# A change to a kernel

A Trainium2 kernel in raw Bass. Each change is traced through the code before it is run; then its result is given, and at the end why.

## The inputs

From the reference program:

~~~python
D_MODEL = 1024
BATCH = 1
SEQ = 256
DEPTH = 2
CTX_LEN = 256
GRID_W = 64
N_MIXERS = 4
ALPHA = (2 * DEPTH) ** 0.25
BETA = (8 * DEPTH) ** -0.25
LN_EPS = 1e-5
ATT_HEADS = 8
ATT_HEAD_DIM = D_MODEL // (2 * ATT_HEADS)
ROPE_THETA = 10000.0
Q_BLOCK = 128
POOL_WINDOWS = (2, 4, 8, 16)
POOL_GROUP = D_MODEL // len(POOL_WINDOWS)
FFT_GROUPS = 4
FFT_GROUP = D_MODEL // FFT_GROUPS
HY_BANDS = 16
HY_EMB = 2 * HY_BANDS + 1
HY_FILTER_HIDDEN = 64
HY_TARGET = 1e-2
HY_FAST = 0.3
HY_SLOW = 1.5
N_EXPERTS = 16
N_GROUPS = 4
EXPERTS_PER_GROUP = N_EXPERTS // N_GROUPS
TOP_K = 2
D_EXPERT = 1024
MOE_BLOCK = 256
kernel_name = "hybrid_diffusion_interleaved_moe_trunk"
_drawn_inputs = setup_inputs
def setup_inputs(seed: int = 0) -> dict:
    key = jax.random.key(seed)
    ks = list(jax.random.split(key, 40))
    f32 = jnp.float32
    def nrm(i, shape, s):
        return jax.random.normal(ks[i], shape, f32) * s
    nA, nB, nC, nD = n_layers_of(0), n_layers_of(1), n_layers_of(2), n_layers_of(3)
    D = D_MODEL
    return {
        "x": nrm(0, (BATCH, SEQ, D), 1.0),
        "c": nrm(1, (BATCH, D), 1.0),
        "ctx": nrm(2, (BATCH, CTX_LEN, D), 1.0),
        "c_ctx": nrm(3, (D,), 1.0),
        "mod_w": nrm(4, (DEPTH, D, 6 * D), 0.3 * D ** -0.5),
        "mod_b": nrm(5, (DEPTH, 6 * D), 0.02),
        "ln_g": 1.0 + nrm(6, (DEPTH, 2, D), 0.02),
        "ln_b": nrm(7, (DEPTH, 2, D), 0.02),
        "attn_wqkv": nrm(8, (nA, D, 3 * D), D ** -0.5),
        "attn_wo": nrm(9, (nA, D, D), BETA * D ** -0.5),
        "attn_lam": nrm(10, (nA, 4, ATT_HEAD_DIM), 0.1),
        "attn_subln": 1.0 + nrm(11, (nA, 2 * ATT_HEAD_DIM), 0.02),
        "pool_w": nrm(12, (nB, len(POOL_WINDOWS), POOL_GROUP, POOL_GROUP), BETA * POOL_GROUP ** -0.5),
        "pool_scale": 1.0 + nrm(13, (nB, D), 0.02),
        "fnet_w": nrm(14, (nC, D, D), BETA * D ** -0.5),
        "fnet_b": nrm(15, (nC, D), 0.02),
        "hy_win": nrm(16, (nD, D, 3 * D), D ** -0.5),
        "hy_bin": nrm(17, (nD, 3 * D), 0.02),
        "hy_conv_w": nrm(18, (nD, 3, 3 * D), 3 ** -0.5),
        "hy_conv_b": nrm(19, (nD, 3 * D), 0.02),
        "hy_f1": nrm(20, (nD, HY_EMB, HY_FILTER_HIDDEN), HY_EMB ** -0.5),
        "hy_fb1": nrm(21, (nD, HY_FILTER_HIDDEN), 0.02),
        "hy_f2": nrm(22, (nD, HY_FILTER_HIDDEN, HY_FILTER_HIDDEN), HY_FILTER_HIDDEN ** -0.5),
        "hy_fb2": nrm(23, (nD, HY_FILTER_HIDDEN), 0.02),
        "hy_f3": nrm(24, (nD, HY_FILTER_HIDDEN, 2 * D), 0.02),
        "hy_freq": 1.0 + nrm(25, (nD, HY_FILTER_HIDDEN), 0.02),
        "hy_skip": nrm(26, (nD, D), 0.1),
        "hy_wo": nrm(27, (nD, D, D), BETA * D ** -0.5),
        "hy_bo": nrm(28, (nD, D), 0.02),
        "router_w": nrm(29, (D, N_EXPERTS), D ** -0.5),
        "router_b": nrm(30, (N_EXPERTS,), 0.01),
        "moe_wg": nrm(31, (DEPTH, N_EXPERTS, D, D_EXPERT), D ** -0.5),
        "moe_wu": nrm(32, (DEPTH, N_EXPERTS, D, D_EXPERT), D ** -0.5),
        "moe_wd": nrm(33, (DEPTH, N_EXPERTS, D_EXPERT, D), BETA * D_EXPERT ** -0.5),
    }
def setup_inputs(seed=0):
    import zlib
    import numpy as np
    out = dict(_drawn_inputs(seed))
    spreads = {}
    factors = {}
    for name, (base, spread) in spreads.items():
        noise = np.random.default_rng([zlib.crc32(name.encode()), seed]).standard_normal(out[name].shape)
        drawn = base * np.exp(spread * noise) if base else spread * noise
        out[name] = __import__('jax').numpy.asarray(drawn.astype(out[name].dtype))
    for name, factor in factors.items():
        out[name] = (out[name] * factor).astype(out[name].dtype)
    return out
~~~

## The kernel

This version passes the check below. Parts that the changes do not touch are left out, as marked.

~~~python
import math
from contextlib import ExitStack
import concourse.bass as bass
from concourse import mybir
F32 = mybir.dt.float32
I32 = mybir.dt.int32
ALU = mybir.AluOpType
ACT = mybir.ActivationFunctionType
AX = mybir.AxisListType.X
P = 128
D = 1024
KT = D // P
TOK = 256
TT = TOK // P
NB = 512
HALF = D // 2
HEADS, HD = 8, 64
HPJ = 4
KEYS = 2 * TOK
KEYT = KEYS // P
NE, NG, EG = 16, 4, 4
SLOTS = 64
DEPTH = 2
ALPHA = (2 * DEPTH) ** 0.25
EPS = 1e-5
LAM_INIT = 0.8 - 0.6 * math.exp(-0.3 * 0)
SCALE = HD ** -0.5
NMOD = 6 * D // NB
SH1, SC1, G1, SH2, SC2, G2 = range(6)
# ... lines 30 to 34 left out
PHASE_A = ([("mod", m) for m in (0, 2, 1, 3)]
# ... lines 36 to 38 left out
EARLY = {("mod", 0): (2, 1), ("mod", 2): (3, 1), ("k", 0): (0, 1), ("mod", 1): (1, 1), ("mod", 3): (6, 1),
         ("q", 0): (1, 2), ("v", 0): (0, 2), ("k", 1): (1, 3), ("q", 1): (0, 3), ("v", 1): (1, 4), ("wo", 0): (0, 4),
         ("wo", 1): (1, 5)}
FREED_BY = {("q", 0): ("mod", 1), ("v", 0): ("k", 0), ("k", 1): ("q", 0), ("q", 1): ("v", 0), ("v", 1): ("k", 1),
            ("wo", 0): ("q", 1), ("wo", 1): ("v", 1)}
SUMS = [(0, m) for m in range(4, NMOD)] + [(1, m) for m in range(NMOD)]
SUMS0 = NMOD - 4
# ... lines 46 to 51 stand in the diff
GROUPS = [(kind, j, t) for j in range(2) for kind, n in (("k", 4), ("q", 2), ("v", 4)) for t in range(n)]
EVAC, _n = [], {"dve": 0, "act": 0}
# ... lines 54 to 59 left out
STEPS = [(j, t, h) for j in range(2) for t in range(TT) for h in range(HPJ)]
NS = len(STEPS)
# ... lines 62 to 71 stand in the diff
C_PICK = C_ROW + 63
C_PLUS = C_PICK + NMOD + 16
C_LT = C_PLUS + 1
C_SUM = C_LT + EG * EG
C_EPS = C_SUM + NE
C_FLAT = C_EPS + 1
C_END = C_FLAT + 1
# ... lines 79 to 98 left out
    half = HD // 2
# ... lines 100 to 117 left out
def trunk(nc, x, c, ctx, c_ctx, mod_w, mod_b, ln_g, ln_b, attn_wqkv, attn_wo, attn_lam, attn_subln,
          pool_w, pool_scale, router_w, router_b, moe_wg, moe_wu, moe_wd, consts, rope, band, out):
    with ExitStack() as st:
# ... lines 121 to 123 left out
        def sem(name):
            if name not in sems:
                sems[name] = st.enter_context(nc.semaphore(name))
            return sems[name]
# ... lines 128 to 132 left out
        cst = sb("cst", C_END)
        rows = [sb(f"rows{i}", NB) for i in range(DEPTH)]
        modp = sb("modp", 2 * NB)
# ... lines 136 to 138 left out
        cols = sb("cols", 472 + 32 + 2)
        stat = sb("stat", 24)
        mv = sb("mv", 6 * TT)
        small = sb("small", 6 * 2 * NE)
# ... lines 143 to 148 left out
        rw = rwa[1]
        both = cols[:, 0:224].rearrange("p (s q m) -> p s q m", s=2, q=4)
        mcol = [both[:, :, :, 0:NMOD], cols[:, 224:320].rearrange("p (s q m) -> p s q m", s=2, q=4)]
        ncol = both[:, :, :, NMOD:]
        hcol = cols[:, 472:504].rearrange("p (w h q c) -> p w h q c", w=2, h=2, q=4)
        pcol = cols[:, 504:506]
        acol = [cols[:, 320 + 16 * n:336 + 16 * n].rearrange("p (s q h) -> p s q h", s=2, q=4) for n in range(3)]
        bcol = [cols[:, 368 + 16 * n:384 + 16 * n].rearrange("p (s q h) -> p s q h", s=2, q=4) for n in range(3)]
        xcol = cols[:, 416:464].rearrange("p (b n q h) -> p b n q h", b=2, n=3, q=4)
        flat = cols[:, 464:472]
        def one(a, k, s=0):
            return a[:, s, k % 4, k // 4:k // 4 + 1]
        def xone(b, n, k):
            return xcol[:, b, n, k % 4, k // 4:k // 4 + 1]
        def slot(s):
            return ring[:, s * UNIT:(s + 1) * UNIT]
# ... lines 165 to 171 left out
        sums = ([modp[:, i * NB:(i + 1) * NB] for i in range(2)] + [extra[:, i * NB:(i + 1) * NB] for i in range(2)]
                + [ring[:, e8 + 2 * D + i * NB:e8 + 2 * D + (i + 1) * NB] for i in range(4)])
# ... lines 174 to 176 left out
        small9 = ring[:, e9 + 2 * D:e9 + 3 * D]
        ybuf = ring[:, e9 + 3 * D:e9 + 4 * D]
        zbuf = [ring[:, e9:e9 + D], small9]
        pr = [work[:, b * 2 * NB:(b + 1) * 2 * NB].rearrange("p (n k) -> p n k", n=2) for b in range(2)]
        att = [tra[:, b * NB:(b + 1) * NB] for b in range(2)]
        aT = [tra[:, (2 + b) * NB:(3 + b) * NB] for b in range(2)]
        oT = [a.rearrange("p (k t) -> p k t", k=KT) for a in (ring[:, e8:e8 + D], tra[:, 0:D])]
# ... lines 184 to 186 left out
        cs = small9[:, 768:1024]
        mx = small[:, 0:4].rearrange("p (b n) -> p b n", b=2)
        nb = small[:, 4:8].rearrange("p (b n) -> p b n", b=2)
        sm = small[:, 8:12].rearrange("p (b n) -> p b n", b=2)
        rs = small[:, 12:16].rearrange("p (b n) -> p b n", b=2)
# ... lines 192 to 199 stand in the diff
        xT8 = work[:, :].rearrange("p (k t) -> p k t", k=KT)
        xg = [tra[:, b * D:(b + 1) * D].rearrange("p (k s) -> p k s", k=KT) for b in range(2)]
# ... lines 202 to 225 left out
            eng.wait_ge(sem("unit_used"), NA + v + 1)
        def early_used(eng, unit):
            eng.wait_ge(sem("unit_used"), A_POS[unit] + 1)
# ... lines 229 to 254 left out
        def further(eng, layer, chunk, body, first=None, end=None):
            eng.wait_ge(sem("routed"), layer + 1)
            chunks = eng.value_load(nchunk[0:1, 0:1], min_val=0, max_val=TOK // SLOTS - 1)
            with eng.If(chunks > 0):
# ... lines 259 to 264 left out
                        body(ci * NE + e, e)
                if end is not None:
# ... lines 267 to 272 stand in the diff
        @block.sync
        def _(sp):
            def load(dst, src, s):
                sp.dma_start(dst, src).then_inc(s, 16)
            load(crow[0:KT], c.rearrange("a (k p) -> (a k) p", p=P), sem("c_loaded"))
            load(crow[KT:2 * KT], c_ctx.rearrange("(k p) -> k p", p=P), sem("c_loaded"))
            load(cst[:, :], consts, sem("consts_loaded"))
            def load_early(unit):
                kind, i = unit
                if unit in FREED_BY:
                    early_used(sp, FREED_BY[unit])
                w, n = {"mod": (mod_w[0], i), "q": (attn_wqkv[0], i), "k": (attn_wqkv[0], 2 + i),
                        "v": (attn_wqkv[0], 4 + i), "wo": (attn_wo[0], i)}[kind]
# ... lines 286 to 298 stand in the diff
                    sp.wait_ge(sem("scores_done"), NS)
                elif v == 4:
                    sp.wait_ge(sem("pv_done"), NS)
                elif v == 5:
                    sp.wait_ge(sem("oT_done"), 2 * TT)
                elif v == 6:
                    sp.wait_ge(sem("mix_done"), 2)
                elif v == 7:
                    normed(sp, 0, 1)
                elif v < RING:
                    sp.wait_ge(sem("unit_used"), NA - RING + v + 1)
# ... lines 310 to 319 left out
            def further_loads(layer):
                def body(n, e):
                    used(sp, first_unit(layer, NE) - 1)
                    sp.wait_ge(sem(f"x{layer}_down"), n + 1)
                    for u in range(EU):
                        w = (moe_wg, moe_wu, moe_wd)[u // 2][layer]
                        src = w[bass.ds(e, 1), (u % 2) * HALF:(u % 2 + 1) * HALF, :].rearrange("e (p k) n -> p (e k) n", p=P)
                        load(slot(u).rearrange("p (k n) -> p k n", k=4), src, sem(f"x{layer}_loaded"))
                further(sp, layer, None, body, end=lambda: sp.wait_ge(sem("further_done"), layer + 1))
            for layer in range(DEPTH):
# ... lines 330 to 332 left out
                if layer == 0:
# ... lines 334 to 337 left out
                    load(slot(s)[:, 2048:2048 + TT * 4 * BAND], band, sem(f"ring_loaded_{s}"))
            for t in range(TT):
                for h in range(2):
                    sp.wait_ge(sem("out_ready"), 2 * t + h + 1)
                    load(out[0, t * P:(t + 1) * P, h * NB:(h + 1) * NB], xn[:, t * D + h * NB:t * D + (h + 1) * NB],
                         sem("stored"))
# ... lines 344 to 359 stand in the diff
                gate = joint[:, g * TOK:(g + 1) * TOK].unsqueeze(1).to_broadcast([P, 2, TOK])
                nc.gpsimd.tensor_tensor(pw[:, g], pw[:, g], gate, ALU.mult).then_inc(sem("pool_gated"), 1)
        @block.tensor
        def _(pe):
            mm = nc.tensor.matmul
            def bank(b, p0=0, p1=P, n0=0, n1=NB):
                return ps[p0:p1, b, n0:n1]
# ... lines 367 to 380 left out
            def turn_tokens(i):
                src = xn[:, i * D:(i + 1) * D] if i < TT else cin[:, i - TT, :]
                for b in range(2):
                    part = 2 * i + b
                    if part == 3:
                        pe.wait_ge(sem("cs_ready"), 2)
                    if part >= 4:
                        pe.wait_ge(sem("hT_copied"), part - 3)
                    turn_blocks(4 + part % 4, src[:, b * NB:(b + 1) * NB]).then_inc(sem("hT_done"), 1)
            def mod_parts(i):
# ... lines 391 to 396 left out
                last.then_inc(sem("unit_used"), 1)
            def mod_columns(i):
                m, bk = PHASE_A[i][1], (2, 3, 6, 7)[i]
                pe.wait_ge(sem("modp_copied"), i + 1)
                for q in range(4):
                    mm(bank(bk, 0, P, 2 * q, 2 * q + 2), sums[i % 2][:, q * P:q * P + P], cst[:, C_TWO:C_TWO + 2],
                       start=True, stop=False, skip_group_check=True)
                    last = mm(bank(bk, 0, P, 2 * q, 2 * q + 2), rows[0][:, q * P:q * P + P], pick(row_at(m), 2),
# ... lines 405 to 411 stand in the diff
                    n = BATCH * b + g
                    j = SUMS[n][1] // 4
                    last = mm(bank(7, 32 * g, 32 * g + 32), cst[:, C_ROW + 31 - j:C_ROW + 63 - j], sums[n % SUM_BUFS],
                              start=n < 4 or SUMS0 <= n < SUMS0 + 4, stop=True, skip_group_check=True)
                last.then_inc(sem("row_done"), 1)
# ... lines 417 to 431 left out
                ins.then_inc(sem("unit_used" if t == (1 if kind == "q" else 3) else "qkv_done"), 1)
# ... lines 433 to 479 left out
                    pe.wait_ge(sem("exp_done"), 2 * (s if s < 10 else s - 1))
# ... lines 481 to 485 left out
            def turn_probs(s):
                pe.wait_ge(sem("att_ready"), s + 1)
                if s:
                    pe.wait_ge(sem("aT_copied"), s)
                turn_blocks(4, att[s % 2]).then_inc(sem("aT_done"), 1)
            def values(s):
                j, t, h = STEPS[s]
                hh = HPJ * j + h
                pe.wait_ge(sem("aT_copied"), s + 1)
                out_of_psum(9 if j == 0 else 19)
                if s:
                    pe.wait_ge(sem("o_copied"), s)
                for k in range(KEYT):
                    last = mm(bank(5, 0, P, 0, P), aT[s % 2][:, k * P:k * P + P], vv[:, k, hh * P:hh * P + P],
                              start=(k == 0), stop=(k == KEYT - 1))
                last.then_inc(sem("pv_done"), 1)
            prev = 9
# ... lines 503 to 509 stand in the diff
                wo = early(("wo", h))
                pe.wait_ge(sem("oT_copied"), 2 * (t + 1))
# ... lines 512 to 524 stand in the diff
                before = [n for n in range(i) if JOB_BANK[n] == bk]
                if before:
                    pe.wait_ge(sem("job_out"), before[-1] + 1)
                what = JOBS[i]
# ... lines 529 to 541 stand in the diff
                    for h in range(2):
# ... lines 543 to 559 stand in the diff
                    prev = i
                if 10 + s in BATCH_AT:
# ... lines 562 to 574 stand in the diff
            pe.wait_ge(sem("aT_copied"), NS)
            pe.wait_ge(sem("o_copied"), NS)
# ... lines 577 to 583 stand in the diff
                    mm(bank(bk), ident, cst[:, 0:NB], start=True, stop=True, skip_group_check=True)
            def open_sums(t, k, start):
                to = bank(2 * t + k // 4)
                to = to.rearrange("p (f k) -> p k f", k=4) if start else to.rearrange("p (k f) -> p k f", k=4)
                return mm(to[:, k % 4, :], xT8[:, k, t * P:t * P + P], ident, start=start and k % 4 == 0, stop=True,
                          skip_group_check=True)
            def route(layer):
# ... lines 591 to 596 left out
                        keep_clock(NT_BANK[2], 3)
# ... lines 598 to 604 stand in the diff
                        last = mm(bank(4, 32 * g, 32 * g + 32, 0, TOK), rwa[layer][:, 32 * k:32 * k + 32],
                                  nT[:, k, :], start=(r == 0), stop=(r == 1), skip_group_check=True)
# ... lines 607 to 612 left out
                for k in range(KT):
                    pe.wait_ge(sem("xT8_act"), (KT + 4) * layer + k + 1)
# ... lines 615 to 617 left out
                tri, every = cst[:, C_TRI:C_TRI + P], cst[:, C_ONE:C_ONE + P]
# ... lines 619 to 660 left out
            def expert(layer, e):
# ... lines 662 to 666 left out
                for b in range(2):
                    for n in range(2):
                        if e2 == 0 and (b, n) == (0, 1):
                            pe.wait_ge(sem("xg_copied"), 4 * (gq + 2 * pr_ + 2))
                        two_halves(4 + b, x_in, ring_unit(v + 2 * b + n), 4 * n).then_inc(sem("unit_used"), 1)
                if pr_ + 1 < PAIRS:
                    pe.wait_ge(sem("sgat_ready"), PAIRS * layer + pr_ + 2)
                    gather(6, e2).then_inc(sem("gather_done"), 1)
# ... lines 675 to 680 stand in the diff
                    turn_weights().then_inc(sem("sw_turned"), 1)
# ... lines 682 to 684 left out
                elif layer == DEPTH - 1:
# ... lines 686 to 691 stand in the diff
                def body(n, e):
# ... lines 693 to 753 left out
                            last.then_inc(sem("unit_used"), 1)
# ... lines 755 to 774 left out
        def _(act):
            def bank(b, n0=0, n1=NB):
                return ps[:, b, n0:n1]
            def load(dst, src, s):
# ... lines 779 to 785 stand in the diff
            load(rb[:, 0:NE], router_b.partition_broadcast(P), "router_loaded")
# ... lines 787 to 826 left out
            def copy_turned(g):
                if g in QK_N:
                    kind, j, t = GROUPS[g]
                    act.wait_ge(sem("qkT_done"), QK_N[g] + 1)
                    src = bank(6).rearrange("p (h t) -> p h t", h=HPJ)
# ... lines 832 to 837 left out
            nc.scalar.activation(lam[:, 2:4], lam[:, 0:2], ACT.Exp).then_inc(sem("lam_exp"), 1)
# ... lines 839 to 843 left out
            def heads_std(t):
                act.wait_ge(sem("ss_ready"), t + 1)
                nc.scalar.activation(ors[:, t, :], ss[:, t, :], ACT.Sqrt).then_inc(sem("ostd_ready"), 1)
# ... lines 847 to 854 stand in the diff
                        evacuate(i)
                        copy_turned(prev)
                        prev = i
# ... lines 858 to 866 stand in the diff
                if s >= 3:
                    j, t, h = STEPS[s - 3]
                    hh = HPJ * j + h
                    act.wait_ge(sem("pv_done"), s - 2)
# ... lines 871 to 882 stand in the diff
                nc.scalar.activation(m_[:, 3:4], m_[:, 1:2], ACT.Sqrt, bias=cst[:, C_EPS:C_EPS + 1])\
                    .then_inc(sem("std_ready"), 1)
            def norm(n, t, h):
# ... lines 886 to 888 left out
                src = zbuf[t][:, h * NB:(h + 1) * NB] if n == 0 else bank(2 * t + h)
                to, src = in_order(n, xn[:, t * D + h * NB:t * D + (h + 1) * NB], src)
                nc.scalar.activation(to, src, ACT.Identity, bias=m_[:, 4:5], scale=m_[:, 2:3]).then_inc(sem("norm_act"), 1)
# ... lines 892 to 962 left out
        def _(dve):
            v_ = nc.vector
            chain = [0]
            def link(ins):
                chain[0] += 1
                ins.then_inc(sem("dve_chain"), 1)
                dve.wait_ge(sem("dve_chain"), chain[0])
            def bank(b, n0=0, n1=NB):
                return ps[:, b, n0:n1]
# ... lines 972 to 982 left out
                    .then_inc(sem("cs_ready"), 1)
# ... lines 984 to 988 left out
            for i in range(4):
                m = PHASE_A[i][1]
                early_used(dve, PHASE_A[i])
                if i >= 2:
                    dve.wait_ge(sem("hcols_done"), i - 1)
                v_.tensor_copy(sums[i % 2], bank((0, 1, 4, 5)[i])).then_inc(sem("modp_copied"), 1)
                dve.wait_ge(sem("hcols_done"), i + 1)
                v_.tensor_scalar(hcol[:, m // 2, m % 2], bank((2, 3, 6, 7)[i], 0, 8).rearrange("p (q c) -> p q c", q=4),
                                 1.0 if m // 2 == SC1 else 0.0, None, ALU.add).then_inc(sem("hcol_ready"), 1)
                if i % 2 == 1:
                    dve.wait_ge(sem("hcol_ready"), i + 1)
# ... lines 1000 to 1020 stand in the diff
                r_ = rows[layer][:, :]
                total = v_.scalar_tensor_tensor(out=r_, in0=r_, scalar=cst[:, C_PLUS:C_PLUS + 1], in1=bank(7), op0=ALU.add,
                                                op1=ALU.add)
                if layer == 1:
                    dve.wait_ge(sem("pscale_loaded"), 32)
                    link(total)
                    total = v_.tensor_tensor(r_, r_, pscale, ALU.mult)
                total.then_inc(sem("rows_ready"), 1)
            dve.wait_ge(sem("attn_small_loaded"), 48)
            lv = lamb.rearrange("p (a b n) -> p a b n", a=2, b=2)
# ... lines 1031 to 1037 stand in the diff
                kind, j, t = GROUPS[g]
                n = QK_N[g]
# ... lines 1040 to 1045 left out
                src = bank(acc_bank(g))
# ... lines 1047 to 1053 left out
                for a in range(2):
                    for b in range(2):
                        last = v_.tensor_tensor(dst[:, :, a, b, :], view[:, :, a, 1 - b, :],
                                                sn[:, a, b, :].unsqueeze(1).to_broadcast([P, heads, q4]), ALU.mult)
                link(last)
# ... lines 1059 to 1074 stand in the diff
                what, src = JOBS[i], bank(JOB_BANK[i])
                kind, _, w = what.partition("_")
                if kind == "g1":
                    h = int(w)
                    v_.tensor_copy(gate1[:, h * NB:(h + 1) * NB], src).then_inc(sem("job_out"), 1)
                elif kind == "gt":
                    v_.tensor_copy(gt[int(w)], src).then_inc(sem("job_out"), 1)
# ... lines 1082 to 1109 stand in the diff
                v_.tensor_tensor(four(rwa[layer]), four(rw), a_, ALU.mult).then_inc(sem("rw_ready"), 1)
            dve.wait_ge(sem("lam_exp"), 1)
            link(v_.tensor_tensor(lam[:, 4:5], lam[:, 3:4], lam[:, 2:3], ALU.subtract))
            link(v_.tensor_scalar(lam[:, 5:6], lam[:, 4:5], -LAM_INIT, None, ALU.add))
            for s in range(NS + 1):
# ... lines 1115 to 1117 left out
                if s < NS:
                    b = s % 2
                    dve.wait_ge(sem("scores_done"), s + 1)
                    link(v_.tensor_reduce(mx[:, b, :], ps[:, score_bank(s):score_bank(s) + 2, :], AX, ALU.max))
                    v_.tensor_scalar(nb[:, b, :], mx[:, b, :], -SCALE, None, ALU.mult).then_inc(sem("nb_ready"), 1)
# ... lines 1123 to 1146 stand in the diff
                link(v_.reciprocal(m_[:, 2:3], m_[:, 3:4]))
                v_.scalar_tensor_tensor(out=m_[:, 4:5], in0=m_[:, 0:1], scalar=-1.0, in1=m_[:, 2:3], op0=ALU.mult,
# ... lines 1149 to 1153 left out
            def norm(n, src):
                m_ = mv[:, 6:12]
                dve.wait_ge(sem("rstd_ready"), TT * n + 2)
                to, src = in_order(n, xn[:, D + NB:2 * D], src)
                v_.tensor_scalar(to, src, m_[:, 0:1], m_[:, 2:3], ALU.subtract, ALU.mult)\
                    .then_inc(sem("norm_dve"), 1)
            def attention_norm():
                for t in range(TT):
                    for h in range(2):
                        c0, c1 = h * NB, (h + 1) * NB
# ... lines 1164 to 1221 left out
                dve.wait_ge(sem("router_loaded"), 48)
# ... lines 1223 to 1273 left out
            def expert(layer, e):
# ... lines 1275 to 1288 left out
                v_.tensor_copy(work[:, NB:2 * NB], bank(7)).then_inc(sem("hTt_copied"), 1)
                if e + 1 < NE:
# ... lines 1291 to 1296 stand in the diff
                def chunk(ci):
                    ci_now[0] = ci
# ... lines 1299 to 1359 left out
~~~

## The check

Each version is built for the chip and then run in the instruction-level simulator with its race detector on. The run must end, and the outputs must be finite and agree with the reference within bounds. A version can fail by a data race, a semaphore race, a deadlock, NaN or inf, wrong values, a read of memory that it has not written, or a refusal by the build. The simulator fills memory that was never written with NaN and refuses most reads of bytes that still belong to an earlier tile. The race detector takes semaphore waits and drains, with what follows from them, as order. Queue order serves between TensorE's matmuls and transposes, except in the row-tile case below; on another engine it does not order a compute instruction's write after an earlier compute instruction's read, whatever the distance. It also counts as data races, when nothing orders them, two engines on one PSUM bank and 32-partition quadrant, reads included; two matmuls from different row tiles of one tiling mode into one bank and quadrant; and two Pool instructions in which different Q7 cores both read or both write the same 16 partitions, the cores being counted from each operand's start partition. A wait on an engine's compute instruction covers its earlier compute instructions. Most reads of SBUF or PSUM bytes last written under another tensor's name are refused, padding included.

## Change 1, to the kernel above

~~~diff
--- before.py
+++ after.py
@@ -46,6 +46,10 @@
 NSUM = len(SUMS)
 SUM_BUFS = 8
 BATCH = 4
+POOLED = (1, 3, 5, 8, 11, 13, 16, 18)
+DIRECT = [n for n in range(NSUM) if n not in POOLED]
+DIRECT_AT = {2: 0, 3: 2, 6: 4, 7: 6, 8: 7, 9: 9, 12: 10, 13: 12, 16: 14, 17: 15, 18: 17, 19: 19}
+LOADS = [0, ("q", 0), 2, ("v", 0), 4, ("k", 1), 6, 7, 9, ("q", 1), 10, 12, ("v", 1), 14, ("wo", 0), 15, 17, 19, ("wo", 1)]
 POOL_UNIT = NE * EU
 LAYER_BASE = [0, POOL_UNIT + 1]
 PAIRS = NE // 2
@@ -62,10 +66,12 @@
 FILL = {s: [] for s in range(NS + 3)}
 for _s in range(10):
     FILL[_s].append(("g", 10 + _s))
-BATCH_AT = {6: 0, 10: 1, 14: 2, 18: 3, 21: 4}
-JOBS = ("cols_0", "g1_0", "g1_1", "cols_1", "gt_0", "joint_0", "joint_1", "rpart", "gt_1")
-JOB_AT = {10: (0,), 11: (1,), 12: (2,), 13: (3, 4), 14: (5, 6), 15: (7, 8)}
-JOB_BANK = (6, 6, 6, 7, 6, 6, 7, 6, 7)
+BATCH_AT = {6: 0, 11: 1, 15: 2, 19: 3, 21: 4}
+JOBS = ("cols_0", "g1_0", "g1_1", "gt_0", "rpart_0", "cols_2", "cols_1", "joint_0", "joint_1", "rpart_1", "gt_1")
+JOB_AT = {10: (0,), 11: (1,), 12: (2,), 13: (3,), 14: (4,)}
+JOB_BANK = (6, 6, 6, 7, 6, 7, 7, 7, 7, 7, 7)
+EARLY_JOBS = 5
+LATE_JOB = {e: EARLY_JOBS + e - 1 for e in range(1, 7)}
 C_ID, C_TRI, C_ONE, C_IOTA = (P * i for i in range(4))
 C_TWO = 4 * P
 C_ROW = C_TWO + 2
@@ -192,8 +198,9 @@
         rl = small[:, 16:18]
         ss = small[:, 32:48].rearrange("p (t h) -> p t h", t=TT)
         lam = small[:, 48:56]
+        lead = small[:, 80:96].rearrange("p (t h) -> p t h", t=TT)
         ors = small[:, 64:80].rearrange("p (t h) -> p t h", t=TT)
-        subln = small9[:, 640:768]
+        subln = small9[:, 640:641]
         crow, csig = work[0:2 * KT, 0:P], work[0:2 * KT, P:2 * P]
         nT = tra[:, :].rearrange("p (k t) -> p k t", k=KT)
         poolT = tra[:, :].rearrange("p (k t) -> p k t", k=KT)
@@ -267,6 +274,11 @@
                     end()
         def columns(w, n):
             return w[:, n * NB:(n + 1) * NB].rearrange("(k p) n -> p k n", p=P)
+        def sum_stage(s, half):
+            return slot(s)[:, half * 2048:half * 2048 + 2048].rearrange("p (k n) -> p k n", k=4)
+        def sum_source(n, half):
+            layer, m = SUMS[n]
+            return columns(mod_w[layer], m)[:, 4 * half:4 * half + 4, :]
         def acc_bank(g):
             return g if g < 4 else g % 2
         block = st.enter_context(nc.Block())
@@ -286,13 +298,25 @@
                 s, _ = EARLY[unit]
                 load(slot(s).rearrange("p (k n) -> p k n", k=KT), columns(w, n), sem(f"early_loaded_{s}"))
             load(xn[:, :].rearrange("p (t n) -> p t n", t=TT), x[0].rearrange("(t p) n -> p t n", p=P), sem("x_loaded"))
-            for unit in EARLY:
+            for unit in (("mod", 0), ("mod", 2), ("k", 0), ("mod", 1), ("mod", 3)):
                 load_early(unit)
                 if unit == ("mod", 2):
                     load(cin, ctx[0].rearrange("(t p) n -> p t n", p=P), sem("ctx_loaded"))
+            early_used(sp, ("mod", 0))
+            for unit in LOADS:
+                if isinstance(unit, tuple):
+                    load_early(unit)
+                    continue
+                for half in range(2):
+                    i = 2 * DIRECT.index(unit) + half
+                    if i >= 2:
+                        sp.wait_ge(sem("half_summed"), i - 1)
+                    load(sum_stage(2, half), sum_source(unit, half), sem(f"direct_loaded_{half}"))
             def slot_free(v):
-                if v < 2:
-                    sp.wait_ge(sem("summed"), NSUM - 1 + v)
+                if v == 0:
+                    sp.wait_ge(sem("half_summed"), 2 * len(DIRECT))
+                elif v == 1:
+                    sp.wait_ge(sem("pool_summed"), len(POOLED))
                 elif v == 2:
                     early_used(sp, ("v", 1))
                 elif v == 3:
@@ -344,16 +368,40 @@
             sp.wait_ge(sem("stored"), 16 * 2 * TT)
         @block.gpsimd
         def _(pool):
-            for n, (layer, m) in enumerate(SUMS):
-                s = 2 + n % 2
-                if n < 2:
-                    pool.wait_ge(sem("unit_used"), s - 1)
-                    pool.wait_ge(sem("early_loaded_6"), 16)
+            gp = nc.gpsimd
+            chain = [0]
+            def link(ins):
+                chain[0] += 1
+                ins.then_inc(sem("pool_chain"), 1)
+                pool.wait_ge(sem("pool_chain"), chain[0])
+            def load_half(i):
+                pool.dma_start(sum_stage(3, i % 2), sum_source(POOLED[i // 2], i % 2)).then_inc(sem(f"pooled_loaded_{i % 2}"), 16)
+            early_used(pool, ("mod", 2))
+            pool.wait_ge(sem("early_loaded_6"), 16)
+            for i in range(2):
+                load_half(i)
+            pool.wait_ge(sem("cs_ready"), 2)
+            pool.wait_ge(sem("hcols_done"), 4)
+            for i in range(2 * len(POOLED)):
+                n, half = POOLED[i // 2], i % 2
+                pool.wait_ge(sem(f"pooled_loaded_{half}"), 16 * (i // 2 + 1))
+                if half == 0 and n >= SUM_BUFS:
+                    pool.wait_ge(sem("row_done"), (n - SUM_BUFS) // BATCH + 1)
+                w, acc = sum_stage(3, half), sums[n % SUM_BUFS]
+                for k in range(4):
+                    kk = 4 * half + k
+                    last = gp.tensor_scalar(w[:, k, :], w[:, k, :], cs[:, 32 * kk:32 * kk + 1], None, ALU.mult)
+                link(last)
+                link(gp.tensor_tensor(w[:, 0:2, :], w[:, 0:2, :], w[:, 2:4, :], ALU.add))
+                if half == 0:
+                    link(gp.tensor_tensor(acc, w[:, 0, :], w[:, 1, :], ALU.add))
                 else:
-                    pool.wait_ge(sem("summed"), n - 1)
-                pool.dma_start(slot(s).rearrange("p (k n) -> p k n", k=KT), columns(mod_w[layer], m))\
-                    .then_inc(sem(f"sum_loaded_{n % 2}"), 16)
-            pool.wait_ge(sem("job_out"), len(JOBS))
+                    link(gp.tensor_tensor(w[:, 0, :], w[:, 0, :], w[:, 1, :], ALU.add))
+                    gp.tensor_tensor(acc, acc, w[:, 0, :], ALU.add).then_inc(sem("pool_summed"), 1)
+                    pool.wait_ge(sem("pool_summed"), i // 2 + 1)
+                if i + 2 < 2 * len(POOLED):
+                    load_half(i + 2)
+            pool.wait_ge(sem("job_out"), JOBS.index("joint_1") + 1)
             pool.wait_ge(sem("pool_loaded"), 16)
             pw = slot(ring_slot(POOL_UNIT)[0])[:, 0:2048].rearrange("p (g k n) -> p g k n", g=4, k=2)
             for g in range(4):
@@ -405,7 +453,8 @@
                               start=False, stop=True, skip_group_check=True)
                 last.then_inc(sem("hcols_done"), 1)
             def row_batch(b):
-                pe.wait_ge(sem("summed"), BATCH * b + BATCH)
+                pe.wait_ge(sem("half_summed"), 2 * sum(n < BATCH * (b + 1) for n in DIRECT))
+                pe.wait_ge(sem("pool_summed"), sum(n < BATCH * (b + 1) for n in POOLED))
                 if b == SUMS0 // BATCH:
                     pe.wait_ge(sem("rows_ready"), 1)
                 for g in range(4):
@@ -503,7 +552,7 @@
             def turn_heads(t):
                 pe.wait_ge(sem("o_normed"), t + 1)
                 if t == 0:
-                    pe.wait_ge(sem("job_out"), len(JOBS))
+                    pe.wait_ge(sem("job_out"), EARLY_JOBS)
                 for b in range(2):
                     turn_blocks((6, 4)[t] + b, osb[:, t, b * NB:(b + 1) * NB]).then_inc(sem("oT_done"), 1)
             def project(t, h):
@@ -512,13 +561,11 @@
                 for k in range(KT):
                     last = mm(bank(2 * t + h), oT[t][:, k, :], wo[:, k, :], start=(k == 0), stop=(k == KT - 1))
                 last.then_inc(sem("unit_used" if t else "mix_done"), 1)
-            def columns_of(bk, src, n):
-                c0 = 0
-                for every in (src[:, :].rearrange("p (q f) -> p q f", q=4), src[:, :].rearrange("p (f q) -> p q f", q=4)):
-                    for q in range(4):
-                        last = mm(bank(bk, 0, P, c0, c0 + n), every[:, q, :], cst[:, C_PICK:C_PICK + n], start=True, stop=True,
-                                  skip_group_check=True)
-                        c0 += n
+            def columns_of(bk, src, s_, n, c0):
+                every = src[:, :].rearrange(("p (q f) -> p q f", "p (f q) -> p q f")[s_], q=4)
+                for q in range(4):
+                    last = mm(bank(bk, 0, P, c0 + q * n, c0 + q * n + n), every[:, q, :], cst[:, C_PICK:C_PICK + n],
+                              start=True, stop=True, skip_group_check=True)
                 return last
             def job(i):
                 bk = JOB_BANK[i]
@@ -529,13 +576,19 @@
                 if i == 0:
                     pe.wait_ge(sem("qkT_copied"), len(QK))
                     pe.wait_ge(sem("rows_ready"), 1)
+                elif what == "gt_0":
+                    pe.wait_ge(sem("rows_ready"), 2)
                 kind, _, n = what.partition("_")
                 if kind == "g1":
                     last = mm(bank(bk), pick(row_at(2 * G1 + int(n))), rows[0][:, :], start=True, stop=True)
-                elif kind == "cols":
-                    if n == "1":
-                        pe.wait_ge(sem("rows_ready"), 2)
-                    last = columns_of(bk, rows[int(n)], (NMOD + 16, NMOD)[int(n)])
+                elif what == "cols_0":
+                    last = columns_of(bk, rows[0], 1, NMOD + 16, 0)
+                elif what == "cols_2":
+                    last = columns_of(bk, rows[0], 0, NMOD + 16, 0)
+                elif what == "cols_1":
+                    pe.wait_ge(sem("rows_ready"), 2)
+                    columns_of(bk, rows[1], 0, NMOD, 0)
+                    last = columns_of(bk, rows[1], 1, NMOD, 4 * NMOD)
                 elif kind == "joint":
                     last = mm(bank(bk), pick(row_at(2 * G1 + int(n))), rows[1][:, :], start=True, stop=True)
                 elif kind == "gt":
@@ -543,17 +596,17 @@
                         last = mm(bank(bk, SLOTS * h, SLOTS * h + SLOTS), pick(row_at(2 * G2 + h), SLOTS), rows[int(n)][:, :],
                                   start=True, stop=True, skip_group_check=True)
                 else:
-                    pe.wait_ge(sem("cols_ready"), 1)
+                    layer = int(n)
+                    pe.wait_ge(sem("cols_ready"), layer + 1)
                     pe.wait_ge(sem("router_loaded"), 48)
                     pe.wait_ge(sem("rw_padded"), 1)
-                    for layer in range(DEPTH):
-                        for r in range(2):
-                            for g in range(4):
-                                k = 4 * r + g
-                                last = mm(bank(bk, 32 * g, 32 * g + 32, layer, layer + 1), rw[:, 32 * k:32 * k + 32],
-                                          one(bcol[2 * layer], k, 1), start=(r == 0), stop=(r == 1), skip_group_check=True)
+                    for r in range(2):
+                        for g in range(4):
+                            k = 4 * r + g
+                            last = mm(bank(bk, 32 * g, 32 * g + 32, 0, 1), rw[:, 32 * k:32 * k + 32],
+                                      one(bcol[2 * layer], k, 1), start=(r == 0), stop=(r == 1), skip_group_check=True)
                 last.then_inc(sem("job_done"), 1)
-            for s in range(NS + 3):
+            for s in range(NS + 1):
                 for kind, i in FILL[s]:
                     group(i)
                     turn(prev)
@@ -562,13 +615,19 @@
                     row_batch(BATCH_AT[10 + s])
                 if s < NS:
                     scores(s)
-                if 2 <= s < NS + 2:
-                    turn_probs(s - 2)
-                if s >= 3:
-                    values(s - 3)
                 if s == NS:
+                    turn_probs(NS - 2)
+                    values(NS - 3)
+                    turn_probs(NS - 1)
+                    values(NS - 2)
+                    values(NS - 1)
                     turn_heads(0)
                     project(0, 0)
+                elif s < NS:
+                    if s >= 2:
+                        turn_probs(s - 2)
+                    if s >= 3:
+                        values(s - 3)
                 for i in JOB_AT.get(s, ()):
                     job(i)
             project(0, 1)
@@ -577,7 +636,7 @@
             turn_heads(1)
             for h in range(2):
                 project(1, h)
-            pe.wait_ge(sem("job_out"), len(JOBS))
+            pe.wait_ge(sem("job_out"), EARLY_JOBS)
             NT_BANK = (4, 6, 5, 7)
             def keep_clock(bk, n):
                 for _ in range(n):
@@ -598,7 +657,7 @@
                 keep_clock(0, 1)
                 pe.wait_ge(sem("nT_act"), 2 * (layer + 1))
                 pe.wait_ge(sem("nT_dve"), 2 * (layer + 1))
-                pe.wait_ge(sem("rw_ready"), 2)
+                pe.wait_ge(sem("rw_ready"), layer + 1)
                 for r in range(2):
                     for g in range(4):
                         k = 4 * r + g
@@ -675,6 +734,8 @@
                 elif layer == DEPTH - 1:
                     last_row(6, 10 + e2).then_inc(sem("lng_spread"), 1)
                 pe.wait_ge(sem("h_ready"), q + 1)
+                if layer == 0 and e - 1 in LATE_JOB:
+                    pe.wait_ge(sem("job_out"), LATE_JOB[e - 1] + 1)
                 turn_hidden().then_inc(sem("hT_turned"), 1)
                 if e + 1 < NE:
                     pe.wait_ge(sem("ssc_ready"), q + 2)
@@ -686,6 +747,8 @@
                     pe.wait_ge(sem("lng_copied"), e2 + 1)
                 for n in range(2):
                     two_halves(6, h_tile, ring_unit(v + 4 + n), 4 * n).then_inc(sem("unit_used"), 1)
+                if layer == 0 and e in LATE_JOB:
+                    job(LATE_JOB[e])
                 pe.wait_ge(sem("ys_ready"), q + 1)
                 scatter(swT[e % 2]).then_inc(sem("scattered"), 1)
             def further_experts(layer):
@@ -779,7 +842,7 @@
                 act.dma_start(dst, src).then_inc(sem(s), 16)
             load(small9[:, 0:256], rope, "attn_small_loaded")
             load(lamb, attn_lam[0].rearrange("a b -> (a b)").partition_broadcast(P), "attn_small_loaded")
-            load(subln, attn_subln[0].partition_broadcast(P), "attn_small_loaded")
+            load(subln, attn_subln.rearrange("a n -> n a"), "attn_small_loaded")
             for b in range(2):
                 load(rw[:, P * b:P * b + P].rearrange("p (k n) -> p k n", k=4)[:, :, 0:NE],
                      router_w[HALF * b:HALF * b + HALF, :].rearrange("(p k) n -> p k n", p=P), "router_loaded")
@@ -847,8 +910,10 @@
             def copy_heads(t):
                 for b in range(2):
                     act.wait_ge(sem("oT_done"), 2 * t + b + 1)
-                    nc.scalar.copy(oT[t][:, 4 * b:4 * b + 4, :],
-                                   bank((6, 4)[t] + b).rearrange("p (k t) -> p k t", k=4)).then_inc(sem("oT_copied"), 1)
+                    if t == b == 0:
+                        act.wait_ge(sem("subln_ready"), 1)
+                    nc.scalar.activation(oT[t][:, 4 * b:4 * b + 4, :], bank((6, 4)[t] + b).rearrange("p (k t) -> p k t", k=4),
+                                         ACT.Copy, scale=subln).then_inc(sem("oT_copied"), 1)
             for s in range(NS + 3):
                 for kind, i in FILL[s]:
                     if kind == "g":
@@ -858,9 +923,10 @@
                 if s < NS:
                     act.wait_ge(sem("nb_ready"), s + 1)
                     for n in range(2):
+                        j, t, h = STEPS[s]
+                        total = lead[:, t, HPJ * j + h:HPJ * j + h + 1] if n == 0 else sm[:, s % 2, 1:2]
                         nc.scalar.activation(pr[s % 2][:, n, :], bank(score_bank(s) + n), ACT.Exp,
-                                             bias=nb[:, s % 2, n:n + 1], scale=SCALE,
-                                             accum_out=sm[:, s % 2, n:n + 1]).then_inc(sem("exp_done"), 1)
+                                             bias=nb[:, s % 2, n:n + 1], scale=SCALE, accum_out=total).then_inc(sem("exp_done"), 1)
                 if 2 <= s < NS + 2:
                     act.wait_ge(sem("aT_done"), s - 1)
                     nc.scalar.copy(aT[s % 2], bank(4)).then_inc(sem("aT_copied"), 1)
@@ -871,12 +937,9 @@
                     nc.scalar.activation(bank(5, P, 2 * P), bank(5, 0, P), ACT.Square,
                                          accum_out=ss[:, t, hh:hh + 1]).then_inc(sem("o_squared"), 1)
                     nc.scalar.copy(osb[:, t, hh * P:hh * P + P], bank(5, 0, P)).then_inc(sem("o_copied"), 1)
-                if s == NS - 1:
-                    heads_std(0)
-                if s == NS:
-                    copy_heads(0)
-            heads_std(1)
-            copy_heads(1)
+            for t in range(TT):
+                heads_std(t)
+                copy_heads(t)
             def std(n, t):
                 act.wait_ge(sem("var_ready"), TT * n + t + 1)
                 m_ = mv[:, 6 * t:6 * t + 6]
@@ -1000,21 +1063,23 @@
                     dve.wait_ge(sem("hT_copied"), 2 * TT)
                     lat_half(i // 2)
             def unit_sum(n):
-                dve.wait_ge(sem(f"sum_loaded_{n % 2}"), 16 * (n // 2 + 1))
                 if n >= SUM_BUFS:
                     dve.wait_ge(sem("row_done"), (n - SUM_BUFS) // BATCH + 1)
-                w = slot(2 + n % 2).rearrange("p (k n) -> p k n", k=KT)
-                acc = sums[n % SUM_BUFS]
+                acc, u = sums[n % SUM_BUFS], DIRECT.index(n)
                 for k in range(KT):
-                    ck = cs[:, 32 * k:32 * k + 1]
+                    half = k // 4
+                    if k % 4 == 0:
+                        dve.wait_ge(sem(f"direct_loaded_{half}"), 16 * (u + 1))
+                    w, ck = sum_stage(2, half)[:, k % 4, :], cs[:, 32 * k:32 * k + 1]
                     if k == 0:
-                        ins = v_.tensor_scalar(acc, w[:, 0, :], ck, None, ALU.mult)
+                        ins = v_.tensor_scalar(acc, w, ck, None, ALU.mult)
                     else:
-                        ins = v_.scalar_tensor_tensor(out=acc, in0=w[:, k, :], scalar=ck, in1=acc, op0=ALU.mult,
-                                                      op1=ALU.add)
-                    if k < KT - 1:
+                        ins = v_.scalar_tensor_tensor(out=acc, in0=w, scalar=ck, in1=acc, op0=ALU.mult, op1=ALU.add)
+                    if k % 4 == 3:
+                        ins.then_inc(sem("half_summed"), 1)
+                        dve.wait_ge(sem("half_summed"), 2 * u + half + 1)
+                    else:
                         link(ins)
-                ins.then_inc(sem("summed"), 1)
             def rows_sum(layer):
                 dve.wait_ge(sem("row_done"), (SUMS0, NSUM)[layer] // BATCH)
                 dve.wait_ge(sem(f"rows_loaded_{layer}"), (6, 4)[layer] * 16)
@@ -1031,7 +1096,7 @@
             link(v_.tensor_tensor(ltmp.rearrange("p (a n) -> p a n", a=2), lv[:, :, 0, :], lv[:, :, 1, :], ALU.mult))
             v_.tensor_reduce(lam[:, 0:2], ltmp.rearrange("p (a n) -> p a n", a=2), AX, ALU.add)\
                 .then_inc(sem("lam_sums"), 1)
-            link(v_.tensor_scalar(subln, subln, 1.0 - LAM_INIT, None, ALU.mult))
+            v_.tensor_scalar(subln, subln, 1.0 - LAM_INIT, None, ALU.mult).then_inc(sem("subln_ready"), 1)
             def evacuate(g):
                 if EVAC[g][0] != "dve":
                     return
@@ -1059,16 +1124,19 @@
                 v_.tensor_tensor(nat[n % 2], rtmp[0], rtmp[1], ALU.add).then_inc(sem("qkv_out_dve"), 1)
             for g in range(10):
                 evacuate(g)
-                unit_sum(g)
+                if g in DIRECT_AT:
+                    unit_sum(DIRECT_AT[g])
             def norm_heads(t):
                 dve.wait_ge(sem("o_copied"), NS - (TT - 1 - t) * HPJ)
                 dve.wait_ge(sem("o_squared"), NS - (TT - 1 - t) * HPJ)
-                v_.tensor_scalar(ss[:, t, :], ss[:, t, :], 1.0 / P, EPS, ALU.mult, ALU.add).then_inc(sem("ss_ready"), 1)
+                link(v_.scalar_tensor_tensor(out=lead[:, t, :], in0=lead[:, t, :], scalar=EPS, in1=lead[:, t, :], op0=ALU.mult,
+                                             op1=ALU.mult))
+                v_.scalar_tensor_tensor(out=ss[:, t, :], in0=ss[:, t, :], scalar=1.0 / P, in1=lead[:, t, :], op0=ALU.mult,
+                                        op1=ALU.add).then_inc(sem("ss_ready"), 1)
                 dve.wait_ge(sem("ostd_ready"), t + 1)
                 link(v_.reciprocal(ors[:, t, :], ors[:, t, :]))
                 o3 = osb[:, t, :].rearrange("p (h n) -> p h n", h=HEADS)
-                link(v_.tensor_tensor(o3, o3, ors[:, t, :].unsqueeze(2).to_broadcast([P, HEADS, P]), ALU.mult))
-                v_.tensor_tensor(o3, o3, subln.unsqueeze(1).to_broadcast([P, HEADS, P]), ALU.mult)\
+                v_.tensor_tensor(o3, o3, ors[:, t, :].unsqueeze(2).to_broadcast([P, HEADS, P]), ALU.mult)\
                     .then_inc(sem("o_normed"), 1)
             def job_out(i):
                 dve.wait_ge(sem("job_done"), i + 1)
@@ -1082,28 +1150,34 @@
                 elif kind == "joint":
                     h = int(w)
                     v_.tensor_copy(joint[:, h * NB:(h + 1) * NB], src).then_inc(sem("job_out"), 1)
-                elif what == "cols_0":
-                    v_.tensor_copy(cols[:, 0:224], src[:, 0:224]).then_inc(sem("job_out"), 1)
-                elif what == "cols_1":
-                    v_.tensor_copy(cols[:, 224:320], src[:, 0:96]).then_inc(sem("job_out"), 1)
+                elif kind == "cols":
+                    c0, n = {"0": (112, 112), "2": (0, 112), "1": (224, 96)}[w]
+                    v_.tensor_copy(cols[:, c0:c0 + n], src[:, 0:n]).then_inc(sem("job_out"), 1)
                     dve.wait_ge(sem("job_out"), i + 1)
-                    for n, (layer, sc, sh) in enumerate(((0, SC2, SH2), (1, SC1, SH1), (1, SC2, SH2))):
-                        g, b = (ncol[:, :, :, 8 * w + 2 * n:8 * w + 2 * n + 2] for w in range(2))
-                        sc_, sh_ = (mcol[layer][:, :, :, 2 * w:2 * w + 2] for w in (sc, sh))
-                        v_.tensor_tensor(acol[n], g, sc_, ALU.mult)
-                        link(v_.tensor_tensor(bcol[n], b, sc_, ALU.mult))
-                        link(v_.tensor_tensor(bcol[n], bcol[n], sh_, ALU.add))
-                        s_ = 0 if n == 1 else 1
-                        v_.tensor_scalar(xcol[:, 0, n], g[:, s_], ALPHA, None, ALU.mult)
-                        link(v_.tensor_scalar(xcol[:, 1, n], b[:, s_], ALPHA, None, ALU.mult))
-                    v_.tensor_scalar(flat, bcol[1][:, 0].rearrange("p q h -> p h q"), cst[:, C_FLAT:C_FLAT + 1], None,
-                                     ALU.mult).then_inc(sem("cols_ready"), 1)
-                    dve.wait_ge(sem("router_loaded"), 48)
-                    scaled_router(0)
+                    if w == "0":
+                        norm_columns(0, 0, SC2, SH2, 1).then_inc(sem("cols_ready"), 1)
+                        dve.wait_ge(sem("cols_ready"), 1)
+                        dve.wait_ge(sem("router_loaded"), 48)
+                        scaled_router(0)
+                    elif w == "1":
+                        link(norm_columns(1, 1, SC1, SH1, 0))
+                        v_.tensor_scalar(flat, bcol[1][:, 0].rearrange("p q h -> p h q"), cst[:, C_FLAT:C_FLAT + 1], None,
+                                         ALU.mult)
+                        norm_columns(2, 1, SC2, SH2, 1).then_inc(sem("cols_ready"), 1)
                 else:
-                    dve.wait_ge(sem("router_loaded"), 48)
-                    v_.tensor_copy(pcol, src[:, 0:2]).then_inc(sem("job_out"), 1)
-                    scaled_router(1)
+                    layer = int(w)
+                    v_.tensor_copy(pcol[:, layer:layer + 1], src[:, 0:1]).then_inc(sem("job_out"), 1)
+                    if layer == 1:
+                        dve.wait_ge(sem("cols_ready"), 2)
+                        scaled_router(1)
+            def norm_columns(n, layer, sc, sh, s_):
+                g, b = (ncol[:, s_, :, 8 * w + 2 * n:8 * w + 2 * n + 2] for w in range(2))
+                sc_, sh_ = (mcol[layer][:, s_, :, 2 * w:2 * w + 2] for w in (sc, sh))
+                v_.tensor_tensor(acol[n][:, s_], g, sc_, ALU.mult)
+                link(v_.tensor_tensor(bcol[n][:, s_], b, sc_, ALU.mult))
+                link(v_.tensor_tensor(bcol[n][:, s_], bcol[n][:, s_], sh_, ALU.add))
+                v_.tensor_scalar(xcol[:, 0, n], g, ALPHA, None, ALU.mult)
+                return v_.tensor_scalar(xcol[:, 1, n], b, ALPHA, None, ALU.mult)
             def scaled_router(layer):
                 four = lambda a: a[:, :].rearrange("p (h q n) -> p h q n", h=2, q=4)
                 a_ = acol[2 * layer][:, 1].rearrange("p q h -> p h q").unsqueeze(3).to_broadcast([P, 2, 4, 32])
@@ -1123,24 +1197,24 @@
                 if s:
                     b = (s - 1) % 2
                     dve.wait_ge(sem("exp_done"), 2 * s)
-                    link(v_.reciprocal(rs[:, b, :], sm[:, b, :]))
-                    link(v_.tensor_tensor(rl[:, b:b + 1], rs[:, b, 1:2], lam[:, 5:6], ALU.mult))
-                    link(v_.tensor_scalar(pr[b][:, 1, :], pr[b][:, 1, :], rl[:, b:b + 1], None, ALU.mult))
+                    j, t, h = STEPS[s - 1]
+                    link(v_.reciprocal(rs[:, b, 1:2], sm[:, b, 1:2]))
+                    link(v_.scalar_tensor_tensor(out=rl[:, b:b + 1], in0=rs[:, b, 1:2], scalar=lead[:, t, HPJ * j + h:HPJ * j + h + 1],
+                                                 in1=lam[:, 5:6], op0=ALU.mult, op1=ALU.mult))
                     if s >= 3:
                         dve.wait_ge(sem("aT_done"), s - 2)
-                    v_.scalar_tensor_tensor(out=att[b], in0=pr[b][:, 0, :], scalar=rs[:, b, 0:1], in1=pr[b][:, 1, :],
+                    v_.scalar_tensor_tensor(out=att[b], in0=pr[b][:, 1, :], scalar=rl[:, b:b + 1], in1=pr[b][:, 0, :],
                                             op0=ALU.mult, op1=ALU.add).then_inc(sem("att_ready"), 1)
-                if 10 + s < NSUM:
-                    unit_sum(10 + s)
+                if 10 + s in DIRECT_AT:
+                    unit_sum(DIRECT_AT[10 + s])
                 if s == 3:
                     rows_sum(0)
                 if s == 12:
                     rows_sum(1)
                 for i in JOB_AT.get(s, ()):
                     job_out(i)
-                if s == NS - 1:
-                    norm_heads(0)
-            norm_heads(1)
+            for t in range(TT):
+                norm_heads(t)
             def deviation(n, t):
                 m_ = mv[:, 6 * t:6 * t + 6]
                 dve.wait_ge(sem("std_ready"), TT * n + t + 1)
@@ -1291,6 +1365,8 @@
                     weights_out(q + 1)
                 used(dve, v + 5)
                 v_.tensor_tensor(ysb, bank(6), gt[layer], ALU.mult).then_inc(sem("ys_ready"), 1)
+                if layer == 0 and e in LATE_JOB:
+                    job_out(LATE_JOB[e])
             def further_experts(layer):
                 x_ = f"x{layer}_"
                 ci_now = [0]
~~~

### Trace

1. Hunks in the diff's order:
   - Constants: `POOLED` (8 sums), `DIRECT` (12), `DIRECT_AT`, `LOADS`; batches move to 6, 11, 15, 19, 21; 11 jobs, 5 early and 6 late on bank 7.
   - Views: `lead` = small 80:96; `subln` becomes one column; half-slot staging in slots 2 and 3.
   - SP: direct halves interleaved with early weights; `slot_free` waits change.
   - Pool: loads its own halves and sums them.
   - PE: `row_batch` waits, `columns_of`, `rpart` per layer, loop tail, late jobs in `expert`.
   - ACT: `subln` as a Copy scale, `accum_out` into `lead`, `heads_std` after the loop.
   - DVE: `unit_sum` by halves, unnormalised attention, `norm_columns`, late `job_out`.

2. Do the sums partition correctly? NSUM is 8 + 12 = 20. DIRECT is 0, 2, 4, 6, 7, 9, 10, 12, 14, 15, 17, 19, in exactly the order of `DIRECT_AT`. Hence `half_summed` reaches 2u+half+1 in order, ending at 24. POOLED has 8 entries, so `pool_summed` ends at 8.

3. Can a staged half be overwritten while read? SP half i waits for `half_summed` >= i-1, meaning half i-2 of the same buffer is finished. For i=2 it waits for 1; for i=23, for 22. DVE waits for `direct_loaded_{half}` at 16(u+1), and only one load per semaphore is outstanding, so partial increments of two DMAs cannot mix. On Pool, `load_half(i + 2)` follows the `link` in half 0, or `pool.wait_ge(sem("pool_summed"), i // 2 + 1)` in half 1. Both are completion waits, so the buffers are closed.

4. Are Pool's arithmetic steps ordered? Four `tensor_scalar` instructions touch separate k rows, then `link(last)`, whose wait covers the earlier three. The fold of 2:4 into 0:2 is linked; half 0 writes `acc` linked; half 1 folds row 1 linked, then adds to `acc`. All operands start at partition 0, so each core keeps its own partitions. The Trainium skill's GPSIMD page requires a wait only where a different core wrote the partitions, and the code waits even here. All operands are SBUF, with a [P,1] scalar from `cs`, guarded by `cs_ready` 2. First use of sums[1] follows `hcols_done` 4, after PE read it. The definition of `extra` is left out, so no alias can be charged to it.

5. Can the row batches deadlock? Batch 0 needs 4 halves and 2 pool sums: DVE groups 2, 3 and pool n=1, 3, none waiting for a row. Batch 1 at s=1 needs 10 halves (unit 7 at group 8) and three pool sums. Batch 2 at s=5 needs `rows_ready` 1, given at DVE s=3 after `row_done` 2. Unit 12 waits for row 2, units 17 and 19 for row 3, issued at s=5. Pool n=8, 11 wait for 1, n=13 for 2, n=16, 18 for 3. Batch 3 at s=9 needs units through 15 (s=7); batch 4 at s=11 needs 19 (s=9). `rows_sum(1)` is at s=12. No cycle.

6. Does SP's serial `LOADS` starve a weight? `("v", 0)` comes after unit 2, needing `half_summed` 2, given at group 2. `("k", 1)` follows unit 4, needing 4, given at group 3. `("q", 1)` follows unit 9, whose last half needs 10, given at group 8; q groups are 14 and 15. `("v", 1)` follows unit 12, needing 14 at s=2; its groups begin at s=6. `("wo", 0)` needs 16, given at s=3. Per-slot counts in EARLY stay in order: slot 0 v, q, wo; slot 1 q, k, v, wo.

7. Is the reused ring safe? v=0 replaces slot 2 after all 24 halves; v=1 replaces slot 3 after 8 pool sums. These match the new owners.

8. Is unnormalised attention equivalent? `att` = p1·rl + p0 with rl = lead·lam/sum1, so it is the old value times sum0. The mean square scales by sum0², and `lead*EPS*lead` scales epsilon equally. The scale cancels after reciprocal root. `lead` has a separate column per (t, head); DVE reads it after `exp_done` 2s and changes it only after the loop. ACT rewrites `pr` after `nb_ready`, which on DVE follows the prior `att` write, and a wait covers earlier instructions.

9. Is `subln` right as a per-partition scale? Each oT block has head elements on partitions, and the load gives [128,1]. DVE scales it, then `subln_ready` guards ACT. `zbuf[1]` shares `small9`, but norm 0 of t=1 depends on oT copied. The skill's ScalarE page permits a per-partition pointer scale.

10. Does the tail at s=NS hang? PE does turn 14, values 13, turn 15, values 14, values 15. ACT at s=16 copies aT 14 and o 13, at 17 aT 15 and o 14, at 18 o 15. These PE waits (aT 15, o 14, aT 16, o 15) are each met by a prior step. ACT then does root 0, copy 0, root 1; DVE's norm 1 waits for the second root, which needs `turn_heads(0)`, which needs norm 0 and `job_out` 5, both earlier on DVE. Closed.

11. Job data: 28 columns × 4 = 112, so `cols_0` fills 112:224 (s=1) and `cols_2` 0:112; `cols_1` is 96 at 224. `norm_columns(0,…,1)` reads only s=1. `cols_2` (index 5) precedes `cols_1`, which reads s=0. `rpart_1` waits for `cols_ready` 2 and reads `rw` before `scaled_router(1)` overwrites it, since DVE awaits `job_done`. `route` waits for layer+1. Joint readers wait for 9, index 8 plus 1. Any readers of the unused halves of `acol` would be on left-out lines.

12. Bank 7: `gt_0` follows `rows_ready` 2, after DVE read the rows. Do late jobs collide with the hidden transpose? DVE copies bank 7 with `hTt_copied`, and the down matmuls consume that copy, so the job comes later, though the exact wait line is left out. The next `turn_hidden` waits for `LATE_JOB[e - 1] + 1`. `job` precedes PE's `ys_ready` wait and DVE's `job_out` follows `ys_ready`, so neither blocks. `turn_weights` has a bank not printed; it already runs beside DVE's bank 7 copy with no printed wait between.

13. Forecast: no fault emerges from the printed lines. The riskiest new access is a late job's write to bank 7 between `turn_hidden` calls, closed by the added `job_out` wait and the copy dependency. Remaining doubt lies with hidden banks and waits.

Verdict before the run: it passes the check (chance of passing: 79 in 100).

### Result

The version passed the check. It also gave the right result on a Trainium2 chip.

## Why change 1 passed

A near version failed with a data race:

~~~text
RaceCondition: Single-core race (core 0)
WRITE(modp) without proper synchronization with prior op READ(modp) which is PE instruction #42, but this WRITE is only synchronized with PE instructions through #41.
Prior Instruction I-884 :  PE Matmult wait:S[modp_copied]>=2 out=[dt.float32@ps_set+1536:[[4096, 128], [1, 2]]] in=[dt.float32@cst_set+512:[[640, 128], [1, 2]], dt.float32@modp_set+512:[[1024, 128], [1, 128]]] start_tensor_calc=True stop_tensor_calc=False tile_size=(128, 128) tile_position=(0, 0) 
[cut]
~~~

From that version to this one:

~~~diff
--- before.py
+++ after.py
@@ -382,4 +382,5 @@
                 load_half(i)
             pool.wait_ge(sem("cs_ready"), 2)
+            pool.wait_ge(sem("hcols_done"), 4)
             for i in range(2 * len(POOLED)):
                 n, half = POOLED[i // 2], i % 2
@@ -657,5 +658,5 @@
                 pe.wait_ge(sem("nT_act"), 2 * (layer + 1))
                 pe.wait_ge(sem("nT_dve"), 2 * (layer + 1))
-                pe.wait_ge(sem("rw_ready"), 2)
+                pe.wait_ge(sem("rw_ready"), layer + 1)
                 for r in range(2):
                     for g in range(4):
~~~

The easiest place to break is the first sum on Pool. `POOLED` starts with n = 1, so its `acc` is `sums[1]`, the second half of `modp`. PE still reads that buffer in `mod_columns` for i = 1 and i = 3, and Pool has a stream of its own. `pool.wait_ge(sem("hcols_done"), 4)` closes this: each `mod_columns` ends by raising `hcols_done`, so 4 covers all four. The rule comes from the message: the write to modp must be ordered after the earlier PE read.

The near version lacked that wait. Its message names the read: a matmul with `modp_copied`>=2, input modp_set+512 and output ps_set+1536. That is `mod_columns(1)`, reading `sums[1]` into bank 3. The write was synchronized only through PE #41, and the read is #42. The cut message does not name the writer; likely it is Pool's first `gp.tensor_tensor(acc, w[:, 0, :], w[:, 1, :], ALU.add)`.

The other line is `pe.wait_ge(sem("rw_ready"), layer + 1)`. The near version asked for 2 in both layers, but the second `scaled_router` now belongs to job 9, issued in expert 5 of layer 0, after that layer's route. PE would likely have hung there (not run).

The trace in hindsight. Step 4 decided it: it ties the first write of `sums[1]` to `hcols_done` 4, the exact pair in the near version's message. Step 11 states that route waits for layer+1 but does not show that a wait for 2 would block layer 0. Step 13 ranked bank 7 as riskier than `sums[1]`. Step 7's slot owners, step 9's `zbuf` order and step 12's hidden-copy wait and bank of `turn_weights` rested on left-out lines; the pass settles them for this version in the checker. The correct chip run is separate evidence.

To carry over. When sums move to another engine's stream and reuse a buffer that PE reads, check that the new writer's first write waits for the last of those reads. When a job is moved later, recount every wait on the semaphores it raises.
